# A change to a kernel

A Trainium2 kernel in raw Bass. Each change is traced through the code before it is run; then its result is given, and at the end why.

## The inputs

From the reference program:

~~~python
D_MODEL = 1024
BATCH = 1
SEQ = 256
DEPTH = 2
CHUNK = 64
Q_BLOCK = 128
EPS = 1e-6
A_HEADS = 4
A_DK = 64
A_DV = 2 * A_DK
B_HEADS = 4
B_DH = 64
IDX_HEADS = 8
IDX_DIM = 32
DSA_TOPK_MAX = 256
C_HEADS = 4
C_Q_LORA = 256
C_KV_LORA = 128
C_NOPE = 32
C_ROPE = 16
C_DV = 64
ROPE_THETA = 10000.0
REL_BUCKETS = 32
REL_MAX_DIST = 128
N_GROUPS = 4
EXPERTS_PER_GROUP = 8
N_EXPERTS = N_GROUPS * EXPERTS_PER_GROUP
TOP_K_IN_GROUP = 2
D_EXPERT = 512
MOE_BLOCK = 256
IN_SPLITS = (A_HEADS * 2 * A_DK, A_HEADS * 2 * A_DK, A_HEADS * A_DV,
             B_HEADS * B_DH, B_HEADS * B_DH, B_HEADS * B_DH,
             IDX_HEADS * IDX_DIM, IDX_DIM, IDX_HEADS,
             C_Q_LORA, C_KV_LORA, C_ROPE)
D_IN = sum(IN_SPLITS)
D_MIX = A_HEADS * A_DV + B_HEADS * B_DH + C_HEADS * C_DV
kernel_name = "hymba_style_diff_dsa_mla_hiermoe"
_drawn_inputs = setup_inputs
def setup_inputs(seed: int = 0) -> dict:
    key = jax.random.key(seed)
    ks = jax.random.split(key, 24)
    f32 = jnp.float32
    def nrm(k, shape, scale):
        return jax.random.normal(k, shape, f32) * scale
    def gain(k, shape):
        return 1.0 + 0.02 * jax.random.normal(k, shape, f32)
    return {
        "x": nrm(ks[0], (BATCH, SEQ, D_MODEL), 1.0),
        "w_in": nrm(ks[1], (DEPTH, D_MODEL, D_IN), D_MODEL ** -0.5),
        "w_out": nrm(ks[2], (DEPTH, D_MIX, D_MODEL), D_MIX ** -0.5),
        "norm_mix": gain(ks[3], (DEPTH, D_MODEL)),
        "norm_ffn": gain(ks[4], (DEPTH, D_MODEL)),
        "rel_bias": nrm(ks[5], (REL_BUCKETS, A_HEADS + B_HEADS), 0.5),
        "lam_q1": nrm(ks[6], (DEPTH, A_DK), 0.1),
        "lam_k1": nrm(ks[7], (DEPTH, A_DK), 0.1),
        "lam_q2": nrm(ks[8], (DEPTH, A_DK), 0.1),
        "lam_k2": nrm(ks[9], (DEPTH, A_DK), 0.1),
        "diff_subln": gain(ks[10], (DEPTH, A_DV)),
        "mla_q_norm": gain(ks[11], (DEPTH, C_Q_LORA)),
        "mla_kv_norm": gain(ks[12], (DEPTH, C_KV_LORA)),
        "w_uq": nrm(ks[13], (DEPTH, C_Q_LORA, C_HEADS * (C_NOPE + C_ROPE)), C_Q_LORA ** -0.5),
        "w_ukv": nrm(ks[14], (DEPTH, C_KV_LORA, C_HEADS * (C_NOPE + C_DV)), C_KV_LORA ** -0.5),
        "w_group": nrm(ks[15], (DEPTH, D_MODEL, N_GROUPS), D_MODEL ** -0.5),
        "b_group": nrm(ks[16], (DEPTH, N_GROUPS), 0.01),
        "w_expert": nrm(ks[17], (DEPTH, D_MODEL, N_EXPERTS), D_MODEL ** -0.5),
        "b_expert": nrm(ks[18], (DEPTH, N_EXPERTS), 0.01),
        "w_gate": nrm(ks[19], (DEPTH, N_EXPERTS, D_MODEL, D_EXPERT), D_MODEL ** -0.5),
        "w_up": nrm(ks[20], (DEPTH, N_EXPERTS, D_MODEL, D_EXPERT), D_MODEL ** -0.5),
        "w_down": nrm(ks[21], (DEPTH, N_EXPERTS, D_EXPERT, D_MODEL), D_EXPERT ** -0.5),
        "norm_final": gain(ks[22], (D_MODEL,)),
    }
def setup_inputs(seed=0):
    import zlib
    import numpy as np
    out = dict(_drawn_inputs(seed))
    spreads = {}
    factors = {'mla_q_norm': 4.51,
     'mla_kv_norm': 3.78,
     'b_group': 4.081,
     'b_expert': 3.679,
     'norm_final': 8.009,
     'lam_q2': 4.663}
    for name, (base, spread) in spreads.items():
        noise = np.random.default_rng([zlib.crc32(name.encode()), seed]).standard_normal(out[name].shape)
        drawn = base * np.exp(spread * noise) if base else spread * noise
        out[name] = __import__('jax').numpy.asarray(drawn.astype(out[name].dtype))
    for name, factor in factors.items():
        out[name] = (out[name] * factor).astype(out[name].dtype)
    return out
~~~

## The kernel

This version passes the check below. Parts that the changes do not touch are left out, as marked.

~~~python
import math
from contextlib import ExitStack
import numpy as np
import concourse.bass as bass
from concourse import mybir
ALU = mybir.AluOpType
ACT = mybir.ActivationFunctionType
AX = mybir.AxisListType
F32 = mybir.dt.float32
BF16 = mybir.dt.bfloat16
U32 = mybir.dt.uint32
I32 = mybir.dt.int32
P = 128
D_MODEL, SEQ, DEPTH, CHUNK = 1024, 256, 2, 64
EPS = 1e-6
A_HEADS, A_DK = 4, 64
A_DV = 2 * A_DK
B_HEADS, B_DH = 4, 64
IDX_HEADS, IDX_DIM = 8, 32
TOPK = min(256, SEQ // 4)
C_HEADS, C_Q_LORA, C_KV_LORA, C_NOPE, C_ROPE, C_DV = 4, 256, 128, 32, 16, 64
# ... lines 22 to 27 left out
TOK = SEQ // P
KD = D_MODEL // P
KE = D_EXPERT // P
SLOTS = 8
SLOT = KD * 512
CAP = 32
# ... lines 34 to 39 stand in the diff
MOST_OVER = (2 * SEQ - 1) // CAP
OVER = -(-MOST_OVER // 8) * 8
NEG = -1e30
TAKEN = -3e38
AQ, AK, AV, BQ, BK, BV, IQ, IK, IW, CQ, CKV, CKR = np.cumsum(
# ... lines 45 to 51 stand in the diff
C_ALL = C_CODE + N_EXPERTS * MORE + 1
LINE = SEQ + P
# ... lines 54 to 57 left out
PJ_EV = 9 + 4 + 2
TR_EV = 2 + 8 + 2 + NS
RMS = 7
def layer_constants():
# ... lines 62 to 73 left out
    for layer in range(DEPTH):
        lam_init = 0.8 - 0.6 * math.exp(-0.3 * layer)
# ... lines 76 to 82 left out
def bucket_one_hot():
    rel = np.arange(LINE) - (SEQ - 1)
    half = REL_BUCKETS // 2
# ... lines 86 to 89 left out
                     * np.float32(half - exact)).astype(np.int32)
    bucket = np.where(rel > 0, half, 0) + np.where(n < exact, n, np.minimum(large, half - 1))
# ... lines 92 to 98 stand in the diff
    if m == ROUNDS - 1:
        late = (BODY - 2, 2)
# ... lines 101 to 103 left out
REFILL = [n for n in range(3 * N_EXPERTS) if n not in EXTRA][SLOTS:SLOTS + 2]
def filled(s, m):
    return 1 + sum(place(n)[0] == s for n in range(3 * BODY * m) if n not in EXTRA)
def at(layer, per_layer, n):
    return layer * per_layer + n
class Own:
    def __init__(self, eng, sem):
        self.eng, self.sem, self.n = eng, sem, 0
# ... lines 112 to 116 left out
    def after(self, n=None):
        self.eng.wait_ge(self.sem, self.n if n is None else n)
# ... lines 119 to 121 left out
def spread(ap, dim, n):
    pat = [list(x) for x in ap.ap]
    pat.insert(dim, [0, n])
    return bass.AP(ap.tensor, ap.offset, pat)
def trunk(nc, x_d, w_in, w_out, norm_mix, norm_ffn, rel_bias, lam_q1, lam_k1, lam_q2, lam_k2,
# ... lines 127 to 131 left out
    with ctx:
        def sb(name, n, dt=F32):
            return ctx.enter_context(nc.sbuf_tensor(name, [P, n], dt))[:, :]
        def sem(name):
            return ctx.enter_context(nc.semaphore(name))
# ... lines 137 to 164 left out
        ssq, mean, rms = sb("ssq", 16), sb("mean", 16), sb("rms", 16)
# ... lines 166 to 184 left out
        zT_flat = take(15 * SEQ)
        zT = zT_flat.rearrange("p (i s) -> p i s", i=15)
# ... lines 187 to 189 left out
        r5 = take(TOK * R5).rearrange("p (t n) -> p t n", t=TOK)
        bv = take(TOK * 256).rearrange("p (t n) -> p t n", t=TOK)
        av_flat = take(TOK * 512)
        av = av_flat.rearrange("p (t n) -> p t n", t=TOK)
# ... lines 194 to 196 left out
        vC = take(TOK * C_HEADS * C_DV).rearrange("p (t n) -> p t n", t=TOK)
        logit = take(1024).rearrange("p (b n) -> p b n", b=2)
        prob = take(1024).rearrange("p (b n) -> p b n", b=2)
        pT = take(1024).rearrange("p (b n) -> p b n", b=2)
        score = (take(P), take(2 * P))
        diag = logit[:, 0, 0:TOK * P].rearrange("p (t s) -> p t s", t=TOK)
        gain_ffn = zT_flat[:, 2048:2048 + D_MODEL]
        extra = (arena[:, ARENA - SLOT:], arena[:, ARENA - 2 * SLOT:ARENA - SLOT],
                 (x.rearrange("p t f -> p (t f)"), bias[:, 0:8, :].rearrange("p h k -> p (h k)")))
# ... lines 206 to 231 left out
        ident = con[:, C_ID:C_ID + P]
# ... lines 233 to 237 left out
        lines = ring[0:8, 7, 512:512 + LINE]
        flip = ring[:, 7, 1024:1024 + P]
        slot_full = [sem(f"slot_full{s}") for s in range(SLOTS)]
        slot_free = [sem(f"slot_free{s}") for s in range(SLOTS)]
        extra_full, gain_f_in = [sem(f"extra_full{i}") for i in range(len(EXTRA))], sem("gain_f_in")
        steps_used, refill_in = sem("steps_used"), [sem(f"refill_in{i}") for i in range(len(REFILL))]
        gain_r_in, wr_ready, cnt_done = sem("gain_r_in"), sem("wr_ready"), sem("cnt_done")
        over_full = [sem(f"over_full{i}") for i in range(3)]
        over_free = sem("over_free")
# ... lines 247 to 261 left out
        pj_done, pj_read, tr_done, tr_read = sem("pj_done"), sem("pj_read"), sem("tr_done"), sem("tr_read")
# ... lines 263 to 266 left out
        mix_ready, wo_done, x_added, x_summed = sem("mix_ready"), sem("wo_done"), sem("x_added"), sem("x_summed")
# ... lines 268 to 289 left out
        def chunk(s, n):
            return ring[:, s, 0:KD * n].rearrange("p (j n) -> p j n", j=KD)
# ... lines 292 to 297 left out
        def load_small(eng, l):
# ... lines 299 to 310 left out
            for dst, src in loads:
                eng.dma_start(dst, src).then_inc(small_in, 16)
        def load_router(eng, l):
# ... lines 314 to 320 left out
            for dst, src in loads:
                eng.dma_start(dst, src).then_inc(router_in, 16)
        block = ctx.enter_context(nc.Block())
        @block.sync
        def _(sp):
            for s in range(SLOTS):
                sp.sem_inc(slot_free[s], 1)
# ... lines 328 to 330 left out
            n5, half = D_IN - IK, KD // 2
            sp.dma_start(chunk(0, n5)[:, 0:half, :], win_v[0][:, 0:half, IK:D_IN]).then_inc(half_in, 16)
            for l in range(DEPTH):
                for i, (a, b) in enumerate(WIN_CHUNKS):
                    sp.wait_ge(slot_free[i], at(l, FILLS[i], 1))
                    sp.sem_inc(passed["sp"], 1)
                    js = slice(half if l == 0 and i == 0 else 0, KD)
                    sp.dma_start(chunk(i, b - a)[:, js, :], win_v[l][:, js, a:b]).then_inc(slot_full[i], 16)
# ... lines 339 to 350 left out
                for i in range(2):
                    sp.wait_ge(slot_free[6 + i], at(l, FILLS[6 + i], 1))
                    sp.dma_start(chunk(6 + i, 512), wout_v[l][:, :, 512 * i:512 * i + 512]
                                 ).then_inc(slot_full[6 + i], 16)
                for m in range(ROUNDS):
                    if m == ROUNDS - 1:
                        sp.wait_ge(over_ready, l + 1)
                        sp.sem_inc(passed["sp"], 1)
                        done = sp.value_load(over_n_i[0:1, 0:1], min_val=0, max_val=MOST_OVER * DEPTH)
                        more = sp.value_load(over_n_i[0:1, 1:2], min_val=0, max_val=MOST_OVER)
                        with sp.If(more > 0):
                            with sp.Fori(0, more) as k:
                                i = done + k
                                e = sp.value_load(over_e_i[0:1, bass.ds(k, 1)], min_val=0, max_val=N_EXPERTS - 1)
                                for c, w in enumerate((gate_v, up_v, down_v)):
                                    sp.wait_ge(slot_free[c], at(l, FILLS[c], filled(c, m) + 1))
                                    sp.wait_ge(over_free, i + 1)
                                    sp.sem_inc(passed["sp"], 1)
# ... lines 369 to 371 left out
                            sp.sem_inc(passed["sp"], 1)
                    for c in (*range(6), 8, 9, 6, 7, *range(10, 3 * BODY)) if m == 0 else range(3 * BODY):
# ... lines 374 to 422 left out
                        sp.wait_ge(slot_free[s], at(l, FILLS[s], fill))
                        if part == 2:
                            sp.dma_start(down_chunk(ring[:, s, :]), down_v[e]).then_inc(slot_full[s], 16)
                        else:
                            sp.dma_start(chunk(s, 512), (gate_v, up_v)[part][e]).then_inc(slot_full[s], 16)
# ... lines 428 to 436 left out
        def _(pool):
# ... lines 438 to 446 left out
            pool.sem_inc(zero_ready, 1)
            def rms_of(own, base, n, spans):
                pool.wait_ge(ssq_ready, base + n)
                pool.sem_inc(passed["pool"], 1)
# ... lines 451 to 457 left out
            for l in range(DEPTH):
# ... lines 459 to 465 left out
                pool.sem_inc(pads_ready, 1)
                rms_of(own, base, 3, [(2, 4, C_Q_LORA), (4, 6, C_KV_LORA)])
                if l < 1:
                    pool.wait_ge(flip_read, 4)
                    nc.gpsimd.memset(bias[0:64, 0:8, SEQ - CHUNK:], NEG).then_inc(bias_ready, 1)
# ... lines 471 to 475 left out
            for t in range(TOK):
                pool.wait_ge(ssq_ready, DEPTH * RMS + TOK + t + 1)
                pool.sem_inc(passed["pool"], 1)
                own.link(nc.gpsimd.tensor_scalar(mean[:, t:t + 1], ssq[:, 2 * t:2 * t + 1], ssq[:, 2 * t + 1:2 * t + 2], EPS,
                                                 ALU.add, ALU.add))
                nc.gpsimd.tensor_tensor(rms[:, t:t + 1], mean[:, t:t + 1], con[:, C_HALF:C_HALF + 1], ALU.pow
                                        ).then_inc(rms_ready, 1)
        @block.scalar
        def _(act):
            def copy(out, in_, **k):
                return nc.scalar.activation(out, in_, ACT.Copy, **k)
# ... lines 487 to 496 left out
            def store_lines():
                act.wait_ge(line_done, 1)
                copy(lines, pv[0:8, 0, 0:LINE]).then_inc(line_copied, 1)
                act.wait_ge(line_copied, 1)
                act.dma_start(lines_d.ap(), lines).then_inc(lines_out, 16)
            def load_bias():
                act.wait_ge(lines_out, 16)
# ... lines 504 to 521 stand in the diff
                    ins.then_inc(pj_read, 1)
                def exp(s):
                    kind, _, t = STEPS[s]
                    act.wait_ge(maxed, at(l, NS, s + 1))
                    if s >= 2:
                        act.wait_ge(tr_done, at(l, TR_EV, 12 + s - 1))
                    for m in range(2):
                        ins = nc.scalar.activation(
                            prob[:, s % 2, m * nk(t):(m + 1) * nk(t)], logit[:, s % 2, m * nk(t):(m + 1) * nk(t)],
                            ACT.Exp, bias=nmax[:, s % 2, m:m + 1], accum_out=den[:, s % 2, m:m + 1])
                    ins.then_inc(exped, 1)
                def turned(s):
                    kind, _, t = STEPS[s]
                    n = (1 if kind == "A" else 2) * nk(t)
                    src = tr_wait()
                    if s >= 2:
                        act.wait_ge(pv_done, at(l, PV_USES, 3 + s - 1))
                    copy(pT[:, s % 2, 0:n], src[:, 0:n]).then_inc(tr_read, 1)
                def mixT(t):
                    act.wait_ge(lam_ready, at(l, 2, 2))
                    for half in range(2):
                        if t == 0:
                            src, read = pj_wait(), pj_read
                        else:
                            act.wait_ge(mix_turned, at(l, 2, half + 1))
                            src, read = lg[:, half], mix_read
                        copy(xT[:, 4 * half:4 * half + 4, t * P:(t + 1) * P], src.rearrange("p (j s) -> p j s", j=4),
# ... lines 549 to 563 stand in the diff
                    if u >= 2:
                        act.wait_ge(index_used, at(l, 8, u - 1))
                    nc.scalar.activation(logit[:, u % 2, 0:2 * nk(t)], src[:, 0:2 * nk(t)], ACT.Relu,
                                         scale=(IDX_DIM * IDX_HEADS) ** -0.5).then_inc(tr_read, 1)
                def flipped(g):
                    if l == 0:
# ... lines 570 to 577 stand in the diff
                nc.scalar.activation(lam_exp, lam_dot, ACT.Exp).then_inc(lam_exped, 1)
                dots_out(2); dots_out(3)
                for t in range(TOK):
                    copy(cT[:, :, t * P:(t + 1) * P], tr_wait()[:, 0:3 * P].rearrange("p (k s) -> p k s", k=3)
                         ).then_inc(tr_read, 1)
                pair(8)
# ... lines 584 to 590 stand in the diff
                map_pair(0); exp(0); exp(1)
# ... lines 592 to 601 stand in the diff
                assert n_pj[0] == PJ_EV and n_tr[0] == TR_EV, (n_pj, n_tr)
                for t in range(TOK):
                    for half in range(TOK - t):
                        act.wait_ge(xnT_done, at(l, 4, 2 * t + half + 1))
                        copy(xT[:, 4 * half:4 * half + 4, t * P:(t + 1) * P],
# ... lines 607 to 612 left out
                def neg_exp(b):
                    return nc.scalar.activation(e_neg[:, b], h_ps[:, :, 0:2, :].rearrange("p c h s -> p c (h s)"),
                                                ACT.Exp, scale=-1.0)
                for m in range(ROUNDS):
                    r = l * ROUNDS + m
                    def wide(n, *dst):
                        for half in range(2):
                            act.wait_ge(wide_done, at(r, WIDE, n + half))
                            copy(dst[half], tr[:, half]).then_inc(wide_read, 1)
# ... lines 622 to 624 left out
                    def products_out(e):
                        act.wait_ge(gu_done, at(r, BODY, e + 1))
                        copy(h_rows, gu_ps).then_inc(gu_read, 1)
# ... lines 628 to 632 left out
                    if m == ROUNDS - 1:
                        act.wait_ge(over_ready, l + 1)
                        act.sem_inc(passed["act"], 1)
                        done = act.value_load(over_n_i[0:1, 0:1], min_val=0, max_val=MOST_OVER * DEPTH)
                        more = act.value_load(over_n_i[0:1, 1:2], min_val=0, max_val=MOST_OVER)
                        with act.If(more > 0):
                            with act.Fori(0, more) as k:
# ... lines 640 to 644 left out
                                copy(h_rows, gu_ps).then_inc(o_gu_read, 1)
# ... lines 646 to 648 left out
                                copy(y, wide_ps).then_inc(o_wide_read, 1)
# ... lines 650 to 675 left out
            for t in range(TOK):
                act.wait_ge(rms_ready, DEPTH * RMS + t + 1)
                act.wait_ge(end_weighted, TOK + t + 1)
                copy(rows[:, t, 512:], rows[:, t, 512:], scale=rms[:, t:t + 1]).then_inc(hn_upper_ready, 1)
        @block.vector
        def _(dve):
# ... lines 682 to 685 left out
            for t in range(TOK):
                dve.wait_ge(x_in[t], 16)
                dve.sem_inc(x_summed, 1)
            dve.wait_ge(consts_in, 16)
            for l in range(DEPTH):
# ... lines 691 to 693 left out
                for t in range(TOK):
                    for half in range(2):
                        js = slice(4 * half, 4 * half + 4)
                        dve.wait_ge(xt_done, at(l, 4, 2 * t + half + 1))
                        v.tensor_tensor(xT_raw[:, js, t * P:(t + 1) * P],
                                        (tr, pv)[t][:, half].rearrange("p (j s) -> p j s", j=4),
                                        spread(gain_T[:, l, js], 2, P), ALU.mult).then_inc(xt_read, 1)
                for t in range(TOK):
                    dve.wait_ge(rms_ready, rbase + t + 1)
                    v.tensor_scalar(diag[:, t], ident, rms[:, t:t + 1], None, ALU.mult).then_inc(diag_ready, 1)
                for t in range(TOK):
                    dve.wait_ge(rms_spread, at(l, TOK, t + 1))
                    dve.wait_ge(xt_read, at(l, 4, 2 * t + 2))
                    v.tensor_tensor(xT[:, :, t * P:(t + 1) * P], xT_raw[:, :, t * P:(t + 1) * P],
# ... lines 708 to 714 stand in the diff
                        own.after()
                dve.sem_inc(ssq_ready, 1)
                dve.wait_ge(pads_ready, l + 1)
                dve.wait_ge(more_consts_in, 16)
                krope = prob[:, 0, 0:TOK * C_ROPE].rearrange("p (t d) -> p t d", t=TOK)
# ... lines 720 to 726 stand in the diff
                for t in range(TOK):
                    own.mark(v.tensor_tensor(kpad[:, t, :, C_NOPE:C_NOPE + C_ROPE], spread(krope[:, t, :], 1, C_HEADS),
                                             spread(krot[:, t, :], 1, C_HEADS), ALU.add))
# ... lines 730 to 736 stand in the diff
                            in1=gain_c[:, o:o + n], op0=ALU.mult, op1=ALU.mult)
                        if i == 0:
# ... lines 739 to 741 left out
                for i in range(2):
                    own.mark(v.tensor_tensor_reduce(out=lam_product, in0=lam_in[:, 2 * i, :], in1=lam_in[:, 2 * i + 1, :],
                                                    scale=1.0, scalar=0.0, op0=ALU.mult, op1=ALU.add,
# ... lines 745 to 750 left out
                def scores(u):
                    t, g = u // 4, u % 4
                    dve.wait_ge(tr_read, at(l, TR_EV, u + 1 if u < 4 else u + 3))
                    for m in range(2):
                        h = g + 4 * m
                        if h > 0:
                            own.after()
# ... lines 758 to 764 stand in the diff
                    for _ in range(TOPK // 8):
                        own.link(v.max(best8, score[t]))
# ... lines 767 to 776 left out
                for t in range(TOK):
                    own.mark(v.tensor_copy(qpad[:, t, :, 0:C_NOPE], qp[:, t, :, 0:C_NOPE]))
                    own.mark(v.tensor_tensor(qrope[:, t], qp[:, t, :, 32:48], spread(cos[:, t, :], 1, C_HEADS), ALU.mult))
                    own.mark(v.tensor_tensor(qrot[:, t, :, 0:8], qp[:, t, :, 40:48], spread(sin[:, t, 0:8], 1, C_HEADS), ALU.mult))
                    own.mark(v.tensor_tensor(qrot[:, t, :, 8:16], qp[:, t, :, 32:40], spread(sin[:, t, 8:16], 1, C_HEADS), ALU.mult))
                own.after()
                dve.sem_inc(pv_read, 1)
                for t in range(TOK):
                    own.mark(v.tensor_tensor(qpad[:, t, :, 32:48], qrope[:, t], qrot[:, t], ALU.add))
                for t in range(TOK):
# ... lines 787 to 791 left out
                    dve.sem_inc(pv_read, 1)
                dve.sem_inc(qk_ready, 1)
# ... lines 794 to 798 left out
                def front(s):
                    kind, i, t = STEPS[s]
                    n = nk(t)
                    scale = {"A": A_DK, "B": B_DH, "C": C_NOPE + C_ROPE}[kind] ** -0.5
                    add = {"A": lambda: spread(bias[:, i, keys(t)], 1, 2), "C": lambda: spread(bias[:, 8, keys(t)], 1, 2),
# ... lines 804 to 808 left out
                    v.scalar_tensor_tensor(out=lt, in0=lg[:, s % 2, 0:2 * n].rearrange("p (m k) -> p m k", m=2),
                                           scalar=scale, in1=add, op0=ALU.mult, op1=ALU.add).then_inc(lg_read, 1)
# ... lines 811 to 814 left out
                def combine(s):
# ... lines 816 to 819 left out
                    if kind == "A":
# ... lines 821 to 823 left out
                        v.scalar_tensor_tensor(out=prob[:, s % 2, 0:n], in0=prob[:, s % 2, n:2 * n], scalar=fac[:, 1:2],
                                               in1=prob[:, s % 2, 0:n], op0=ALU.mult, op1=ALU.add).then_inc(mixed_p, 1)
                def finish(s):
                    kind, i, t = STEPS[s]
                    dve.wait_ge(pv_done, at(l, PV_USES, 3 + s + 1))
                    src = pv[:, (3 + s) % 2, 0:P]
# ... lines 830 to 834 left out
                    if kind == "A":
                        v.tensor_scalar(dst, src, rden[:, s % 4, 0:1], None, ALU.mult).then_inc(pv_read, 1)
# ... lines 837 to 841 left out
                    else:
                        v.tensor_tensor(dst, src.rearrange("p (m d) -> p m d", m=2),
                                        spread(rden[:, s % 4, :], 2, 64), ALU.mult).then_inc(pv_read, 1)
# ... lines 845 to 861 left out
                v.tensor_tensor(wr, wr, spread(gain_R[:, l, :], 2, R_COLS), ALU.mult).then_inc(wr_ready, 1)
# ... lines 863 to 865 left out
                dve.sem_inc(ssq_ready, 1)
# ... lines 867 to 872 left out
                dve.sem_inc(ssq_ready, 1)
                def part(t, half):
# ... lines 875 to 880 stand in the diff
                    p = slice(64 * half, 64 * half + 64)
                    return (v.scalar_tensor_tensor(
                        out=rows[:, t, :].rearrange("q (j p) -> q p j", j=KD)[:, p, :],
                        in0=part(t, half).rearrange("q (p j) -> q p j", j=KD), scalar=rms[:, 14 + t:15 + t],
                        in1=gain_ffn.rearrange("q (p j) -> q p j", j=KD)[:, p, :], op0=ALU.mult, op1=ALU.mult))
                def squares(t):
                    dve.wait_ge(x_added, at(l, 4, 2 * t + 2))
                    v.tensor_tensor_reduce(out=zT_flat[:, t * D_MODEL:(t + 1) * D_MODEL], in0=x[:, t, :], in1=x[:, t, :],
                                           scale=1.0, scalar=0.0, op0=ALU.mult, op1=ALU.add,
                                           accum_out=ssq[:, 14 + t:15 + t]).then_inc(ssq_ready, 1)
                def route(t):
                    dve.wait_ge(router_done, at(l, TOK, t + 1))
                    own.link(v.scalar_tensor_tensor(out=rlog[:, t, :], in0=pv[:, t, 0:R_COLS], scalar=rms[:, 14 + t:15 + t],
                                                    in1=br, op0=ALU.mult, op1=ALU.add))
# ... lines 895 to 900 left out
                    own.link(v.tensor_tensor(ev, ev, spread(gneg, 2, PER_GROUP), ALU.add))
# ... lines 902 to 905 left out
                def rank(t):
                    own.link(v.tensor_scalar(ngmax[:, t:t + 1], top_g[:, t, 0:1], -1.0, None, ALU.mult))
                    dve.sem_inc(gmax_ready, 1)
                    own.mark(v.tensor_tensor(shifted[:, t:t + 1], top[:, t, 1:2], top[:, t, 0:1], ALU.subtract))
                    own.link(v.max_index(idx8, top[:, t, :], elog[:, t, :]))
                    dve.sem_inc(emax_ready, 1)
# ... lines 912 to 928 left out
                dve.sem_inc(chosen_ready, 1)
# ... lines 930 to 949 left out
                def hidden(b, ready, turned):
# ... lines 951 to 956 left out
                    v.tensor_copy(pgT[:, b].rearrange("p t s -> p (t s)"), pgt_ps).then_inc(turned, 1)
                for m in range(ROUNDS):
# ... lines 959 to 963 left out
                    def select(q):
                        own.link(v.tensor_tensor(pk, spread(spread(con[:, C_IOTA1:C_IOTA1 + CAP], 1, QUAD), 1, TOK),
                                                 spread(posm[:, :, cols(q)], 3, CAP), ALU.is_equal))
                        dve.sem_inc(pick_ready, 1)
                    def weigh_picked(q):
# ... lines 969 to 973 left out
                        dve.sem_inc(pgate_ready, 1)
                    if m == ROUNDS - 1:
                        dve.wait_ge(over_ready, l + 1)
                        dve.sem_inc(passed["dve"], 1)
                        done = dve.value_load(over_n_i[0:1, 0:1], min_val=0, max_val=MOST_OVER * DEPTH)
                        more = dve.value_load(over_n_i[0:1, 1:2], min_val=0, max_val=MOST_OVER)
                        with dve.If(more > 0):
                            with dve.Fori(0, more) as k:
# ... lines 982 to 992 left out
                                dve.sem_inc(o_pick, 1)
# ... lines 994 to 996 left out
                                dve.sem_inc(passed["dve"], 1)
# ... lines 998 to 1002 left out
                    if m < 1:
# ... lines 1004 to 1018 left out
                        dve.sem_inc(over_ready, 1)
# ... lines 1020 to 1027 left out
                    dve.sem_inc(passed["dve"], 1)
# ... lines 1029 to 1045 left out
            for t in range(TOK):
                dve.wait_ge(rms_ready, DEPTH * RMS + t + 1)
                dve.wait_ge(end_weighted, t + 1)
                v.tensor_scalar(rows[:, t, 0:512], rows[:, t, 0:512], rms[:, t:t + 1], None, ALU.mult).then_inc(hn_ready, 1)
        @block.tensor
        def _(pe):
            mm, turn_ = nc.tensor.matmul, nc.tensor.transpose
            pe.sem_inc(over_free, 1)
            pe.wait_ge(zero_ready, 1)
            for l in range(DEPTH):
                n_pj, n_tr = [0], [0]
                def pj_bank():
                    n = n_pj[0]
                    n_pj[0] += 1
                    if n >= 2:
                        pe.wait_ge(pj_read, at(l, PJ_EV, n - 1))
                    return pj[:, n % 2]
# ... lines 1063 to 1068 left out
                def turn_x(t, half):
                    bank = pj_bank() if t == 0 else lg[:, half]
                    for j in range(4):
                        f = (4 * half + j) * P
                        ins = turn_(bank[:, j * P:(j + 1) * P], rows[:, t, f:f + P], ident)
                    ins.then_inc(pj_done if t == 0 else mix_turned, 1)
                def arrived(i):
                    pe.wait_ge(slot_full[i], 16 * at(l, FILLS[i], 1))
                def columns(out, w):
                    for j in range(KD):
                        ins = mm(out, w[:, j], xT[:, j, :], start=(j == 0), stop=(j == KD - 1))
                    return ins
                def z_rows(out, i, n, c, m, t, src=xT):
                    for j in range(KD):
                        ins = mm(out, src[:, j, t * P:(t + 1) * P], chunk(i, n)[:, j, c:c + m],
                                 start=(j == 0), stop=(j == KD - 1))
                    return ins
                def pair(i, c):
# ... lines 1087 to 1095 stand in the diff
                    for m in range(2):
                        for u in (s, s + 1):
                            kind, i, t = STEPS[u]
                            n = nk(t)
                            if kind == "A":
                                a, q, k, d = 64 * (i % 2), zT[:, 2 * (i // 2) + m, :], zT[:, 4 + 2 * (i // 2) + m, :], A_DK
                            elif kind == "B":
                                a, q, k, d = 64 * i, zT[:, 8 + m, :], zT[:, 10 + m, :], B_DH
# ... lines 1104 to 1109 left out
                def turn_p(s):
# ... lines 1111 to 1115 left out
                    bank = tr_bank()
# ... lines 1117 to 1119 left out
                def values(s):
# ... lines 1121 to 1124 left out
                    bank = pv[:, (3 + s) % 2]
# ... lines 1126 to 1141 left out
                for t in range(TOK):
                    pe.wait_ge(x_summed, at(l, TOK, t + 1))
                    for half in range(2):
                        for j in range(4):
                            ins = turn_((tr, pv)[t][:, half, j * P:(j + 1) * P], x_steps[:, t, 4 * half + j], ident)
                        ins.then_inc(xt_done, 1)
                n5 = D_IN - IK
# ... lines 1149 to 1151 left out
                for t in range(TOK):
                    bank = pj_bank()
                    for half in range(2):
                        if t == 0 and l == 0 and half == 0:
                            pe.wait_ge(half_in, 16)
                        elif t == 0:
                            arrived(0)
# ... lines 1159 to 1165 stand in the diff
                        for u in range(TOK):
                            pe.wait_ge(diag_ready, at(l, TOK, u + 1))
                            mm(rms_ps[:, u], con[:, C_ONE:C_ONE + P], diag[:, u], start=True, stop=True
                               ).then_inc(rms_spread, 1)
                if l == 0:
# ... lines 1171 to 1179 stand in the diff
                    for m in range(2):
                        for i in range(2):
                            a = IDX_DIM * (u % 4 + i)
                            ins = mm(banks[i][:, m * nk(t):(m + 1) * nk(t)], zT[a:a + 32, 12 + m, t * P:(t + 1) * P],
                                     zT[a:a + 32, 14, 0:nk(t)], start=True, stop=True, tile_position=(a, 0))
                            if m == 1:
                                ins.then_inc(tr_done, 1)
                def flips(g):
                    if l == 0:
                        if g >= 2:
                            pe.wait_ge(flip_read, g - 1)
                        for i in range(2):
                            ins = mm(lg[:, g % 2, SEQ * i:SEQ * i + SEQ], flip, bias[:, 2 * g + i, :], start=True, stop=True)
# ... lines 1193 to 1205 stand in the diff
                for t in range(TOK):
                    pe.wait_ge(cn_ready, at(l, 2, t + 1))
                    bank = tr_bank()
                    for k in range(3):
                        ins = turn_(bank[:, k * P:(k + 1) * P], cn[:, t, k * P:(k + 1) * P], ident)
                    ins.then_inc(tr_done, 1)
                columns(bq_bank[:, SEQ:2 * SEQ], chunk(2, 512)[:, :, P:2 * P]).then_inc(pj_done, 1)
# ... lines 1213 to 1227 left out
                pe.wait_ge(pv_read, at(l, PV_USES, 1))
                mm(pv[:, 0, 0:384], cT[:, 2, P:2 * P], wukv, start=True, stop=True).then_inc(pv_done, 1)
# ... lines 1230 to 1236 stand in the diff
                    for g in range(2):
                        for t in range(TOK):
                            ins = turn_(bank[:, g * SEQ + t * P:g * SEQ + (t + 1) * P],
                                        pad[:, t, 2 * g:2 * g + 2, :].rearrange("p h d -> p (h d)"), ident)
                    ins.then_inc(tr_done, 1)
                arrived(3)
                pair(3, 0)
# ... lines 1244 to 1246 left out
                pair(4, 0)
                turn_p(0); turn_p(1); logits(2)
                arrived(5)
                bank = pj_bank()
                z_rows(bank, 5, 512, 0, 512, 0).then_inc(pj_done, 1)
                values(0); values(1); turn_p(2); turn_p(3)
# ... lines 1253 to 1259 stand in the diff
                columns(map_bank[:, 0:SEQ], chunk(4, 512)[:, :, 2 * P:3 * P])
                turn_p(6); turn_p(7)
# ... lines 1262 to 1268 stand in the diff
                    for j in range(j0, j1):
                        ins = mm(av_bank, xT[:, j, P:2 * P], chunk(5, 512)[:, j, :], start=(j == 0), stop=(j == KD - 1))
                    return ins
                av_rows(0, 2)
                pe.wait_ge(pj_read, at(l, PJ_EV, 12))
                logits(10)
# ... lines 1275 to 1281 stand in the diff
                        pe.wait_ge(lg_read, at(l, NS, NS))
                    turn_x(t, 0)
                    turn_x(t, 1)
                def out_half(t, half, k0=0, k1=KD):
# ... lines 1286 to 1289 left out
                    for k in range(k0, k1):
                        if k % 4 == 0:
                            if t == 0:
                                pe.wait_ge(pj_read, at(l, PJ_EV, PJ_EV - 1 + k // 4))
                            else:
                                pe.wait_ge(mix_read, at(l, 2, 1 + k // 4))
                        ins = mm(pj[:, half], xT[:, k, t * P:(t + 1) * P], chunk(6 + half, 512)[:, k, :],
                                 start=(k == 0), stop=(k == KD - 1))
                    if k1 == KD:
                        ins.then_inc(wo_done, 1)
# ... lines 1300 to 1333 left out
                def open_sum(t, half):
                    return mm(acc[t][half], ident, x[:, t, 512 * half:512 * half + 512], start=True, stop=False,
# ... lines 1336 to 1344 stand in the diff
                open_sum(1, 0)
# ... lines 1346 to 1403 left out
                for m in range(ROUNDS):
# ... lines 1405 to 1416 left out
                    def consumed(c):
                        n = m * 3 * BODY + c
                        if n not in EXTRA:
                            pe.sem_inc(slot_free[place(n)[0]], 1)
# ... lines 1421 to 1436 left out
                    def turned(e):
                        q, i, c = e // QUAD, e % QUAD, spot(e, 0)
                        pe.wait_ge(gu_read, at(r, BODY, e + 1))
                        consumed(c)
                        consumed(c + 1)
                        if i == 0:
                            pe.wait_ge(pgate_ready, at(r, 2, q + 1))
                        if e > 0:
                            pe.wait_ge(pgt_read, at(r, BODY, e))
                        turns(i).then_inc(h_done, 1)
# ... lines 1447 to 1453 left out
                    def add(e):
# ... lines 1455 to 1460 left out
                    if m == ROUNDS - 1:
                        pe.wait_ge(over_ready, l + 1)
                        pe.sem_inc(passed["pe"], 1)
                        done = pe.value_load(over_n_i[0:1, 0:1], min_val=0, max_val=MOST_OVER * DEPTH)
                        more = pe.value_load(over_n_i[0:1, 1:2], min_val=0, max_val=MOST_OVER)
                        with pe.If(more > 0):
                            with pe.Fori(0, more) as k:
# ... lines 1468 to 1481 left out
                                pe.sem_inc(over_free, 1)
# ... lines 1483 to 1543 left out
~~~

## The check

Each version is built for the chip and then run in the instruction-level simulator with its race detector on. The run must end, and the outputs must be finite and agree with the reference within bounds. A version can fail by a data race, a semaphore race, a deadlock, NaN or inf, wrong values, a read of memory that it has not written, or a refusal by the build. The simulator fills memory that was never written with NaN and refuses most reads of bytes that still belong to an earlier tile. The race detector takes semaphore waits and drains, with what follows from them, as order. Queue order serves between TensorE's matmuls and transposes, except in the row-tile case below; on another engine it does not order a compute instruction's write after an earlier compute instruction's read, whatever the distance. It also counts as data races, when nothing orders them, two engines on one PSUM bank and 32-partition quadrant, reads included; two matmuls from different row tiles of one tiling mode into one bank and quadrant; and two Pool instructions in which different Q7 cores both read or both write the same 16 partitions, the cores being counted from each operand's start partition. A wait on an engine's compute instruction covers its earlier compute instructions. Most reads of SBUF or PSUM bytes last written under another tensor's name are refused, padding included.

## Change 1, to the kernel above

~~~diff
--- before.py
+++ after.py
@@ -34,6 +34,7 @@
 QUAD = P // CAP
 HALF = D_EXPERT // 2
 BODY = 8
+RING = (0, 1, 2, 3, 4, 5, 7, 6)
 ROUNDS = N_EXPERTS // BODY
 EXTRA = (8, 9, 10)
 MORE = SEQ // CAP - 1
@@ -45,7 +46,7 @@
     [0, 512, 512, 512, 256, 256, 256, 256, 32, 8, 256, 128]).tolist()
 D_IN = CKR + C_ROPE
 WIN_CHUNKS = ((IK, D_IN), (BV, IK), (BQ, BV), (AQ, AK), (AK, AV), (AV, BQ))
-R5 = D_IN - IW
+R5 = D_IN - IK
 C_ID, C_HALF, C_TRI, C_ONE, C_IOTA1, C_IOTA0 = 0, 128, 144, 272, 400, 432
 C_COS, C_SIN, C_LAM, C_THR, C_CODE = 464, 496, 528, 532, 539
 C_FIRST = C_TRI
@@ -92,7 +93,7 @@
     return (np.arange(REL_BUCKETS)[:, None] == bucket[None, :]).astype(np.float32)
 def place(n):
     n -= len(EXTRA) * (n > EXTRA[-1])
-    return n % SLOTS, n // SLOTS + 2
+    return RING[n % SLOTS], n // SLOTS + 2
 FILLS = [1 + sum(place(n)[0] == s for n in range(3 * N_EXPERTS) if n not in EXTRA) for s in range(SLOTS)]
 def chunks_of(m):
     order = [(e, part) for e in range(BODY) for part in range(3)]
@@ -504,18 +505,20 @@
                 act.dma_start(bias[:, 0:8, :], bass.AP(lines_d, 0, [[1, P], [LINE, 8], [1, SEQ]])).then_inc(bias_in, 16)
             for l in range(DEPTH):
                 n_pj, n_tr = [0], [0]
-                def pj_wait():
+                def pj_wait(frees=None):
                     act.wait_ge(pj_done, at(l, PJ_EV, n_pj[0] + 1))
                     n_pj[0] += 1
+                    if frees is not None:
+                        act.sem_inc(slot_free[frees], 1)
                     return pj[:, (n_pj[0] - 1) % 2]
                 def tr_wait():
                     act.wait_ge(tr_done, at(l, TR_EV, n_tr[0] + 1))
                     n_tr[0] += 1
                     return tr[:, (n_tr[0] - 1) % 2]
-                def pair(i):
-                    copy(zT[:, i:i + 2, :], pj_wait().rearrange("p (i s) -> p i s", i=2)).then_inc(pj_read, 1)
-                def map_pair(i):
-                    src = pj_wait().rearrange("p (h s) -> p h s", h=2)
+                def pair(i, frees=None):
+                    copy(zT[:, i:i + 2, :], pj_wait(frees).rearrange("p (i s) -> p i s", i=2)).then_inc(pj_read, 1)
+                def map_pair(i, frees=None):
+                    src = pj_wait(frees).rearrange("p (h s) -> p h s", h=2)
                     for h in range(2):
                         for m in range(2):
                             ins = copy(zT[64 * h:64 * h + 64, i + m, :], src[64 * m:64 * m + 64, h, :])
@@ -549,15 +552,11 @@
                              scale=gsub if half == 0 else 1.0).then_inc(read, 1)
                 square_sums(l)
                 for t in range(TOK):
-                    src = pj_wait()[:, 0:R5]
+                    src = pj_wait(0 if t == TOK - 1 else None)[:, 0:R5]
                     act.wait_ge(rms_ready, l * RMS + t + 1)
                     copy(r5[:, t, :], src, scale=rms[:, t:t + 1]).then_inc(pj_read, 1)
                 if l == 0:
                     store_lines()
-                src = pj_wait()
-                for g in range(4):
-                    ins = copy(zT[32 * g:32 * g + 32, 14, :], src[0:32, 0:SEQ])
-                ins.then_inc(pj_read, 1)
                 def dots_out(u):
                     t = u // 4
                     src = tr_wait()
@@ -570,8 +569,9 @@
                         act.wait_ge(flip_done, g + 1)
                         copy(bias[:, 2 * g:2 * g + 2, :].rearrange("p h k -> p (h k)"), lg[:, g % 2]).then_inc(flip_read, 1)
                 pair(12)
+                copy(zT[:, 14, :], pj_wait()[:, 0:SEQ]).then_inc(pj_read, 1)
                 dots_out(0); dots_out(1)
-                copy(bv, pj_wait().rearrange("p (t n) -> p t n", t=TOK)).then_inc(pj_read, 1)
+                copy(bv, pj_wait(1).rearrange("p (t n) -> p t n", t=TOK)).then_inc(pj_read, 1)
                 if l == 0:
                     load_bias()
                 act.wait_ge(lam_ready, at(l, 2, 1))
@@ -584,7 +584,7 @@
                 dots_out(4); dots_out(5)
                 flipped(0); flipped(1)
                 dots_out(6); dots_out(7)
-                pair(10)
+                pair(10, 2)
                 flipped(2); flipped(3)
                 for dst in (qcT, kcT):
                     copy(dst, tr_wait().rearrange("p (g s) -> p g s", g=2)).then_inc(tr_read, 1)
@@ -592,10 +592,10 @@
                 map_pair(4); turned(0); turned(1); exp(2); exp(3)
                 copy(av[:, 0, :], pj_wait()).then_inc(pj_read, 1)
                 turned(2); turned(3); exp(4); exp(5)
-                map_pair(2); turned(4); turned(5); exp(6); exp(7); turned(6); turned(7); exp(8); exp(9)
-                map_pair(6); turned(8); turned(9); exp(10); exp(11)
+                map_pair(2, 3); turned(4); turned(5); exp(6); exp(7); turned(6); turned(7); exp(8); exp(9)
+                map_pair(6, 4); turned(8); turned(9); exp(10); exp(11)
                 turned(10); turned(11); exp(12)
-                copy(av[:, 1, :], pj_wait()).then_inc(pj_read, 1)
+                copy(av[:, 1, :], pj_wait(5)).then_inc(pj_read, 1)
                 mixT(0)
                 exp(13); turned(12); turned(13); exp(14); exp(15); turned(14); turned(15)
                 mixT(1)
@@ -708,7 +708,7 @@
                                     spread(rms_ps[:, t], 1, KD), ALU.mult).then_inc(xs_ready, 1)
                 for t in range(TOK):
                     dve.wait_ge(pj_read, at(l, PJ_EV, 1 + t))
-                    for i, (a, n) in enumerate(((CQ - IW, C_Q_LORA), (CKV - IW, C_KV_LORA))):
+                    for i, (a, n) in enumerate(((CQ - IK, C_Q_LORA), (CKV - IK, C_KV_LORA))):
                         own.mark(v.tensor_tensor_reduce(
                             out=cn[:, t, 0:n], in0=r5[:, t, a:a + n], in1=r5[:, t, a:a + n], scale=1.0, scalar=0.0,
                             op0=ALU.mult, op1=ALU.add, accum_out=ssq[:, 2 + 2 * i + t:3 + 2 * i + t]))
@@ -720,7 +720,7 @@
                 krot = prob[:, 1, 0:TOK * C_ROPE].rearrange("p (t d) -> p t d", t=TOK)
                 cos = con[:, C_COS:C_COS + 32].rearrange("p (t d) -> p t d", t=TOK)
                 sin = con[:, C_SIN:C_SIN + 32].rearrange("p (t d) -> p t d", t=TOK)
-                kr = r5[:, :, CKR - IW:]
+                kr = r5[:, :, CKR - IK:]
                 own.mark(v.tensor_tensor(krope, kr, cos, ALU.mult))
                 own.mark(v.tensor_tensor(krot[:, :, 0:8], kr[:, :, 8:16], sin[:, :, 0:8], ALU.mult))
                 own.link(v.tensor_tensor(krot[:, :, 8:16], kr[:, :, 0:8], sin[:, :, 8:16], ALU.mult))
@@ -730,7 +730,7 @@
                 dve.wait_ge(small_in, at(l, 16 * SMALL, 16 * SMALL))
                 dve.wait_ge(rms_ready, rbase + 3)
                 for t in range(TOK):
-                    for i, (a, n) in enumerate(((CQ - IW, C_Q_LORA), (CKV - IW, C_KV_LORA))):
+                    for i, (a, n) in enumerate(((CQ - IK, C_Q_LORA), (CKV - IK, C_KV_LORA))):
                         o = i * C_Q_LORA
                         ins = v.scalar_tensor_tensor(
                             out=cn[:, t, o:o + n], in0=r5[:, t, a:a + n], scalar=rms[:, 2 + 2 * i + t:3 + 2 * i + t],
@@ -758,7 +758,7 @@
                         prev = bias[:, 8, keys(t)] if h == 0 else score[t]
                         own.mark(v.scalar_tensor_tensor(
                             out=score[t], in0=logit[:, u % 2, m * nk(t):(m + 1) * nk(t)],
-                            scalar=r5[:, t, h:h + 1], in1=prev, op0=ALU.mult, op1=ALU.add))
+                            scalar=r5[:, t, IDX_DIM + h:IDX_DIM + h + 1], in1=prev, op0=ALU.mult, op1=ALU.add))
                     own.after()
                     dve.sem_inc(index_used, 1)
                 def top_k(t):
@@ -875,6 +875,8 @@
                     return x[:, t, 512 * half:512 * half + 512]
                 def add_half(t, half):
                     dve.wait_ge(wo_done, at(l, 4, 2 * t + 2 - half))
+                    if t == TOK - 1:
+                        dve.sem_inc(slot_free[6 + half], 1)
                     v.tensor_tensor(part(t, half), pj[:, half], part(t, half), ALU.add).then_inc(x_added, 1)
                 def rows_half(t, half):
                     dve.wait_ge(rms_ready, rbase + 6 + t)
@@ -1087,9 +1089,6 @@
                     bank = pj_bank()
                     columns(bank[:, 0:SEQ], chunk(i, 512)[:, :, c:c + P])
                     columns(bank[:, SEQ:2 * SEQ], chunk(i, 512)[:, :, c + P:c + 2 * P]).then_inc(pj_done, 1)
-                def used(s):
-                    pe.wait_ge(pj_done, at(l, PJ_EV, n_pj[0]))
-                    pe.sem_inc(slot_free[s], 1)
                 def logits(s):
                     if s >= 2:
                         pe.wait_ge(lg_read, at(l, NS, s))
@@ -1159,7 +1158,7 @@
                         pe.wait_ge(xt_read, at(l, 4, 2 * t + half + 1))
                         for j in range(4 * half, 4 * half + 4):
                             ins = mm(bank[:, 0:R5], xT_raw[:, j, t * P:(t + 1) * P],
-                                     chunk(0, n5)[:, j, IW - IK:IW - IK + R5], start=(j == 0), stop=(j == KD - 1))
+                                     chunk(0, n5)[:, j, :], start=(j == 0), stop=(j == KD - 1))
                     ins.then_inc(pj_done, 1)
                     if t == 0:
                         pe.wait_ge(more_consts_in, 16)
@@ -1171,9 +1170,12 @@
                     pe.wait_ge(tables_in, 32)
                     mm(pv[0:8, 0, 0:LINE], table, onehot, start=True, stop=True).then_inc(line_done, 1)
                 pe.wait_ge(xs_ready, at(l, TOK, TOK))
-                bank = pj_bank()
-                columns(bank[0:IDX_DIM, 0:SEQ], chunk(0, n5)[:, :, 0:IDX_DIM]).then_inc(pj_done, 1)
-                used(0)
+                def turn_keys():
+                    bank = pj_bank()
+                    pe.wait_ge(pj_read, at(l, PJ_EV, TOK))
+                    for t in range(TOK):
+                        ins = turn_(bank[:, t * P:(t + 1) * P], spread(r5[:, t, 0:IDX_DIM], 1, P // IDX_DIM), ident)
+                    ins.then_inc(pj_done, 1)
                 def index_dots(u):
                     t = u // 4
                     banks = tr_bank(), tr_bank()
@@ -1193,13 +1195,13 @@
                         ins.then_inc(flip_done, 1)
                 arrived(1)
                 pair(1, IQ - BV)
+                turn_keys()
                 bv_bank = pj_bank()
                 z_rows(bv_bank[:, 0:256], 1, 512, 0, 256, 0)
                 pe.wait_ge(pj_read, at(l, PJ_EV, 4))
                 index_dots(0)
                 z_rows(bv_bank[:, 256:512], 1, 512, 0, 256, 1).then_inc(pj_done, 1)
                 index_dots(2)
-                used(1)
                 arrived(2)
                 bq_bank = pj_bank()
                 columns(bq_bank[:, 0:SEQ], chunk(2, 512)[:, :, 0:P])
@@ -1230,7 +1232,6 @@
                 pair(2, BK - BQ)
                 flips(2)
                 flips(3)
-                used(2)
                 pe.wait_ge(qk_ready, l + 1)
                 for pad in (qpad, kpad):
                     bank = tr_bank()
@@ -1253,7 +1254,6 @@
                 pe.wait_ge(pj_read, at(l, PJ_EV, 7))
                 logits(4)
                 pair(3, 256)
-                used(3)
                 values(2); values(3); turn_p(4); turn_p(5); logits(6)
                 values(4); values(5)
                 map_bank = pj_bank()
@@ -1262,7 +1262,6 @@
                 pe.wait_ge(pj_read, at(l, PJ_EV, 9))
                 logits(8); values(6); values(7)
                 columns(map_bank[:, SEQ:2 * SEQ], chunk(4, 512)[:, :, 3 * P:4 * P]).then_inc(pj_done, 1)
-                used(4)
                 turn_p(8); turn_p(9)
                 av_bank = pj_bank()
                 def av_rows(j0, j1):
@@ -1275,7 +1274,6 @@
                 av_rows(2, 5)
                 values(8); values(9); turn_p(10); turn_p(11); values(10); values(11); logits(12)
                 av_rows(5, KD).then_inc(pj_done, 1)
-                used(5)
                 def turn_mix(t):
                     pe.wait_ge(mix_ready, at(l, 2, t + 1))
                     if t == 1:
@@ -1336,9 +1334,6 @@
                               skip_group_check=True)
                 out_half(1, 0, KD // 2)
                 open_sum(0, 0)
-                pe.wait_ge(wo_done, at(l, 4, 4))
-                for s in (6, 7):
-                    pe.sem_inc(slot_free[s], 1)
                 turn_xn(1)
                 router(1)
                 open_sum(0, 1)
~~~

### Trace

1. The diff, in order.
 - `RING`, `place`: slot order 0–5, 7, 6.
 - `R5 = D_IN - IK`: width of `r5` and of its PSUM output.
 - ACT `pj_wait/pair/map_pair(frees)`: `slot_free` increments move to ACT.
 - r5 loop frees slot 0. The four key copies go; one copy into `zT[:, 14, :]` follows `pair(12)`. Slots 1–5 are freed at named events.
 - DVE: r5 offsets use `IK`; the score scalar moves to `IDX_DIM + h`; `add_half` frees 6 and 7.
 - PE: `used` and its waits go; r5 matmul takes all of chunk 0; `turn_keys` replaces the key `columns`; the `wo_done` wait goes.

2. Offsets. The cumulative sums give BQ 1536, BV 2048, IQ 2304, IK 2560, IW 2592, CQ 2600, CKV 2856, CKR 2984, D_IN 3000. R5 goes from 408 to 440, equal to `n5`, so `chunk(0, n5)[:, j, :]` has the width of `bank[:, 0:R5]`. 440 fp32 is 1760 bytes, inside one 2 KiB bank. In r5 the keys are 0:32, index weights 32:40, CQ at 40, CKV at 296, CKR at 424:440. The scalar `IDX_DIM + h` covers 32 to 39. `CQ - IK`, `CKV - IK` and `CKR - IK` match in each printed reader.

3. Space: `take(TOK * R5)` grows by 64 floats, 256 bytes a partition. The size of `arena` and most takes are left out, so no total can be formed. Later takes shift towards the tail that `extra` reuses; the waits for those loads are also left out.

4. Are the keys the same values? Before, `columns` used `xT`, which is `xT_raw` times the spread `rms`. Now r5 is the `xT_raw` product, scaled in `copy(r5[:, t, :], src, scale=rms[:, t:t + 1])`. The same number results, up to rounding. `spread(r5[:, t, 0:IDX_DIM], 1, P // IDX_DIM)` has pattern [row,128],[0,4],[1,32]; its transpose puts key d on partitions d, 32+d, 64+d and 96+d. That is what the four copies produced, and `index_dots` reads `zT[a:a + 32, 14, ...]` at a = 0, 32, 64 and 96. The score algebra holds.

5. Is the operand legal? Its partition comes from dim 0 and the later steps are 0 and 1 inside a row. The Trainium skill asks exactly that of dim 0 and treats later dims as element steps. Input is 128 by 128 elements, output `bank[:, t*P:(t+1)*P]`, all fp32. Whether the builder of a transpose accepts a three-dim input is not shown; other printed transposes pass two-dim ones. This stays a risk, not a finding.

6. PJ event order, layer 0. PE: r5 t=0 (n=0, bank 0), r5 t=1 (n=1, bank 1), `pair(1, ...)` (n=2, bank 0, waits `pj_read` 1), keys (n=3, bank 1, waits 2), bv (n=4, bank 0, waits 3). ACT: r5, r5, `pair(12)`, the zT 14 copy, `dots_out(0)`, `dots_out(1)`, bv. The orders agree, and the total stays 15. `turn_keys` also waits `pj_read` at 2, which is completion of both r5 copies, so r5 is written before PE reads it and bank 1 has been read. In layer 1 the same wait is 17.

7. Does `index_dots(0)` see the keys? It follows `pe.wait_ge(pj_read, at(l, PJ_EV, 4))`; the fourth increment is now the zT 14 copy, the third `pair(12)`. ACT needs nothing from `index_dots` before that copy, so there is no cycle. In layer 1, ACT overwrites r5 after `pj_done` 16, which covers PE's layer 0 transposes, and rewrites zT 14 after `pj_done` 19.

8. Is each slot freed only after its last reader?
 - Slot 0: event 2, r5 t=1; the key `columns` is gone, so nothing later reads chunk 0.
 - Slot 1: the bv event, after `pair(1, ...)` and both halves of `z_rows`.
 - Slot 2: `pair(10, 2)` meets `pair(2, BK - BQ)`; the bq columns come earlier.
 - Slot 3: ACT's `map_pair(0)`, `map_pair(4)`, av 0, `map_pair(2, 3)` meet PE's `pair(3, 0)`, `pair(4, 0)`, `z_rows` of 5, `pair(3, 256)`. Correct.
 - Slot 4: `map_pair(6, 4)` meets the `map_bank` columns at 2P and 3P, the last use.
 - Slot 5: av 1 meets `av_rows(5, KD)`.
 ACT waits for PE's completion before `act.sem_inc`, and that wait covers PE's earlier reads.

9. Slots 6 and 7. In `add_half(1, half)` the wait is `2 * t + 2 - half`: 4 for half 0, 3 for half 1. PE ends with `out_half(1, 0, KD // 2)`, half 0, the fourth. So slot 7 is freed at 3 and slot 6 at 4, each after t=0's matmuls too. `x_added` is counted four to a layer, so each half frees once. The new ring order suits this: slot 7 is refilled before slot 6.

10. Could increments by ACT, DVE and PE on one `slot_free` meet a wait in different ways? Slot 0: SP's own increment gives 1; SP waits 1 and fills; ACT gives 2; SP waits 2 and fills; PE's `consumed` needs that fill through `slot_full`. Each increment is ordered behind the preceding wait by the DMA. At the layer's end the value is FILLS + 1, what `at(1, FILLS[i], 1)` asks, and ACT's layer 1 increment follows that fill. Slots 6 and 7 run likewise with DVE.

11. Fills: 96 − 3 = 93 non-extra chunks = 11·8 + 5. Slots 0–4 get 12 expert fills, slots 5, 6 and 7 get 11, so FILLS is unchanged. `filled` and `consumed` both use `place`. In round 0 chunks 6 and 7 go to slots 7 and 6, each with fill 2. `REFILL` gives n = 11 and 12, slots 0 and 1, unaffected. Overflow uses slots 0–2 only. Any hard-coded slot in the omitted lines cannot be judged.

12. Waits that go with `used` and `wo_done`: PE's waits on its own work. Did they separate row tiles? `index_dots` takes its banks from `tr_bank`, and `logits` waits `lg_read`; those remain. `open_sum(0, 1)` and `turn_xn(1)` lose only a PE self-wait, and PE queue order serves there. DMA overwrites of slots 6 and 7 are held by DVE's wait.

13. Weighing. No printed line yields a race, a cycle or a wrong offset. The riskiest new access is `turn_keys`' read of r5, closed by `pe.wait_ge(pj_read, at(l, PJ_EV, TOK))`. Residual risks are refusal of the repeated three-dim transpose input, the unseen arena total, and rounding near the top-k threshold. The forecast is a pass.

Verdict before the run: it passes the check (chance of passing: 77 in 100).

### Result

The version was refused by the build.

~~~text
AssertionError: matmul: the stationary operand (lhsT) lowers to [[12480, 128], [0, 4], [1, 32]], which must be a [K, M] pattern with exactly one free dimension (got 3 dims including the partition dim); slice or rearrange lhsT so its free dims merge (the compiler back end: "RHS AP can only have one free dimension")
  line 1536, in kernel: trunk(nc, *args, out)
  line 1052, in trunk: @block.tensor
  line 1198, in _: turn_keys()
  line 1177, in turn_keys: ins = turn_(bank[:, t * P:(t + 1) * P], spread(r5[:, t, 0:IDX_DIM], 1, P // IDX_DIM), ident)
~~~

## Why change 1 failed

Another version passed the same check. Against the failing version:

~~~diff
--- before.py
+++ after.py
@@ -200,6 +200,7 @@
         prob = take(1024).rearrange("p (b n) -> p b n", b=2)
         pT = take(1024).rearrange("p (b n) -> p b n", b=2)
         score = (take(P), take(2 * P))
+        ik4 = logit[:, 1, 0:TOK * P].rearrange("p (t n) -> p t n", t=TOK)
         diag = logit[:, 0, 0:TOK * P].rearrange("p (t s) -> p t s", t=TOK)
         gain_ffn = zT_flat[:, 2048:2048 + D_MODEL]
         extra = (arena[:, ARENA - SLOT:], arena[:, ARENA - 2 * SLOT:ARENA - SLOT],
@@ -241,6 +242,7 @@
         slot_full = [sem(f"slot_full{s}") for s in range(SLOTS)]
         slot_free = [sem(f"slot_free{s}") for s in range(SLOTS)]
         extra_full, gain_f_in = [sem(f"extra_full{i}") for i in range(len(EXTRA))], sem("gain_f_in")
+        ik_spread = sem("ik_spread")
         steps_used, refill_in = sem("steps_used"), [sem(f"refill_in{i}") for i in range(len(REFILL))]
         gain_r_in, wr_ready, cnt_done = sem("gain_r_in"), sem("wr_ready"), sem("cnt_done")
         over_full = [sem(f"over_full{i}") for i in range(3)]
@@ -554,6 +556,10 @@
                 for t in range(TOK):
                     src = pj_wait(0 if t == TOK - 1 else None)[:, 0:R5]
                     act.wait_ge(rms_ready, l * RMS + t + 1)
+                    ins = copy(ik4[:, t, :].rearrange("p (g d) -> p g d", d=IDX_DIM), spread(src[:, 0:IDX_DIM], 1, P // IDX_DIM),
+                               scale=rms[:, t:t + 1])
+                    if t == TOK - 1:
+                        ins.then_inc(ik_spread, 1)
                     copy(r5[:, t, :], src, scale=rms[:, t:t + 1]).then_inc(pj_read, 1)
                 if l == 0:
                     store_lines()
@@ -1172,9 +1178,9 @@
                 pe.wait_ge(xs_ready, at(l, TOK, TOK))
                 def turn_keys():
                     bank = pj_bank()
-                    pe.wait_ge(pj_read, at(l, PJ_EV, TOK))
+                    pe.wait_ge(ik_spread, l + 1)
                     for t in range(TOK):
-                        ins = turn_(bank[:, t * P:(t + 1) * P], spread(r5[:, t, 0:IDX_DIM], 1, P // IDX_DIM), ident)
+                        ins = turn_(bank[:, t * P:(t + 1) * P], ik4[:, t, :], ident)
                     ins.then_inc(pj_done, 1)
                 def index_dots(u):
                     t = u // 4
~~~

The build stops at `ins = turn_(bank[:, t * P:(t + 1) * P], spread(r5[:, t, 0:IDX_DIM], 1, P // IDX_DIM), ident)` inside `turn_keys`. `spread` inserts `[0, n]` at position 1 of the pattern, so the data operand becomes `[[12480, 128], [0, 4], [1, 32]]`: a partition dim and two free dims.

A step of 0 with count 4 over a run of 32 cannot merge into one step-and-count pair, so no single free dim of 128 describes it. The message states the deciding rule: the stationary operand must be "a [K, M] pattern with exactly one free dimension". It also shows that this transpose is checked as a matmul with its data operand as `lhsT`.

In the repair, ACT does the repetition. Its `copy` writes `ik4[:, t, :]` as 4 groups of 32, reading `spread(src[:, 0:IDX_DIM], 1, P // IDX_DIM)` from PSUM under the same `scale=rms[:, t:t + 1]`. PE then transposes `ik4[:, t, :]`, 128 contiguous floats in one free dim.

Because PE now reads `ik4`, its wait becomes `pe.wait_ge(ik_spread, l + 1)`; the increment sits on the last of the two copies. This cures the fault: the refused pattern no longer reaches the stationary operand, and the four copies of the keys are really laid out in SBUF.

On a chip. The build refuses this version, so no program exists and nothing reaches a chip.

The trace in hindsight. Step 5 went wrong. It saw the pattern `[row,128],[0,4],[1,32]` in step 4 and noted that "other printed transposes pass two-dim ones", then left the builder's acceptance as "a risk, not a finding". It rested legality on the Trainium skill's rule about dim 0, which governs partitions and says nothing of how many free dims a stationary operand may have.

The printed code gave a warning. The other printed transposes take plain two-dim slices or, for `pad[:, t, 2 * g:2 * g + 2, :].rearrange("p h d -> p (h d)")`, explicitly merge the free dims first. `spread` elsewhere in the printed kernel feeds VectorE operands, as in `spread(krope[:, t, :], 1, C_HEADS)`, never a transpose's data operand. The refused form was therefore new to the printed TensorE calls, and its two free dims cannot merge.

Step 4's claim that the values agree up to rounding was never reached by this run: not run in this version. Step 13's forecast of a pass was false: it listed this refusal only among the residual risks. The trace named no other fault.

To carry over. When a change feeds a broadcast or strided view to a matmul or transpose as its stationary operand, write out the pattern and check that its free dims merge into one; a repeat such as `[0, 4], [1, 32]` does not, even where VectorE and ScalarE operands take it.
